# Two transformer layers with attention mixers, gated FFNs and modulated norms

A Trainium2 kernel in Tile, and a series of changes to it. Each change is traced through the code, then its result is given.

Weights arrive as a stream of [128, 1024] pieces through four `w32` buffers. ACT and DVE split each piece into a high and a low F32R part, and `mm3` accumulates three products per tile in PSUM. PSUM holds four `acc` banks, two `dense` slots and two `side` slots, and every matmul and transpose passes through `tc.keep_in_program_order`. Attention work is queued with `later` as closures, and `step` emits them between projection matmuls, so the emission order on PE is fixed by unit counts. ACT, DVE and Pool instructions that do not pass through it may be reordered when ready, and a tile's slot passes on only when all accesses to the tile are done.

## The inputs

The reference program's inputs, by name, type and shape:

~~~text
x: float32 [1, 256, 1024]
norm_mix: float32 [1, 1024]
norm_ffn: float32 [1, 1024]
norm_final: float32 [1024]
ffn_w_up: float32 [1, 1024, 5632]
ffn_conv_w: float32 [1, 3, 5632]
ffn_conv_b: float32 [1, 5632]
ffn_w_down: float32 [1, 2816, 1024]
moba_w_qkv: float32 [1, 1024, 3072]
moba_w_o: float32 [1, 1024, 1024]
rwkv_mu: float32 [0, 6, 1024]
rwkv_w_rkv: float32 [0, 3, 1024, 1024]
rwkv_w0: float32 [0, 1024]
rwkv_w1: float32 [0, 1024, 64]
rwkv_w2: float32 [0, 64, 1024]
rwkv_a0: float32 [0, 1024]
rwkv_a1: float32 [0, 1024, 64]
rwkv_a2: float32 [0, 64, 1024]
rwkv_g1: float32 [0, 1024, 160]
rwkv_g2: float32 [0, 160, 1024]
rwkv_k_k: float32 [0, 1024]
rwkv_k_a: float32 [0, 1024]
rwkv_r_k: float32 [0, 16, 64]
rwkv_gn_w: float32 [0, 1024]
rwkv_gn_b: float32 [0, 1024]
rwkv_w_o: float32 [0, 1024, 1024]
ssd_w_in: float32 [0, 1024, 5152]
ssd_conv_w: float32 [0, 4, 3072]
ssd_conv_b: float32 [0, 3072]
ssd_dt_bias: float32 [0, 32]
ssd_a_log: float32 [0, 32]
ssd_d: float32 [0, 32]
ssd_norm_w: float32 [0, 2048]
ssd_w_out: float32 [0, 2048, 1024]
conf_w_pw1: float32 [0, 1024, 2048]
conf_b_pw1: float32 [0, 2048]
conf_dw_w: float32 [0, 31, 1024]
conf_dw_b: float32 [0, 1024]
conf_ln_w: float32 [0, 1024]
conf_ln_b: float32 [0, 1024]
conf_w_pw2: float32 [0, 1024, 1024]
conf_b_pw2: float32 [0, 1024]
c_2: float32 [1, 1024]
w_mod_2: float32 [1, 1024, 9216]
b_mod_2: float32 [1, 9216]
g_ffn1_2: float32 [1, 1024]
w1_gate_2: float32 [1, 1024, 2816]
w1_up_2: float32 [1, 1024, 2816]
w1_down_2: float32 [1, 2816, 1024]
g_mix_2: float32 [1, 1024]
w_in_2: float32 [1, 1024, 3080]
b_f_2: float32 [1, 8]
g_q_2: float32 [1, 8, 64]
g_k_2: float32 [1, 8, 64]
w_o_2: float32 [1, 1024, 1024]
g_ffn2_2: float32 [1, 1024]
w2_gate_2: float32 [1, 1024, 2816]
w2_up_2: float32 [1, 1024, 2816]
w2_down_2: float32 [1, 2816, 1024]
~~~

## The kernel

This version passes the check below.

~~~python
from contextlib import ExitStack
import numpy as np
import concourse.bass as bass
import concourse.tile as tile
from concourse import mybir
from concourse.masks import make_identity
from concourse._compat import with_exitstack
F32 = mybir.dt.float32
F32R = mybir.dt.float32r
AF = mybir.ActivationFunctionType
ALU = mybir.AluOpType
AX = mybir.AxisListType
P = 128
T = 256
D = 1024
KT = D // P
NJ = 2816 // P
NPAIR = 8
PC = 1024
EPS = 1e-6
BIG = float(2.0**100)
def _stream():
    s = []
    for w in ("a", "b"):
        for p in range(NPAIR):
            s += [(w, "q", p), (w, "k", p)]
            if p == 2:
                s += [(w, "v", i) for i in range(4)]
            if p == V1_AFTER[w]:
                s += [(w, "v", i) for i in range(4, 8)]
        s += [(w, "o", p) for p in range(NPAIR)]
        for f in ("0", "1") if w == "a" else ("2",):
            for j in range(NJ):
                s += [(f, "g", j), (f, "u", j)]
                if j >= LAG:
                    s.append((f, "d", j - LAG))
            s += [(f, "d", j) for j in range(NJ - LAG, NJ)]
    return s
LAG = 3
V1_AFTER = {"a": 5, "b": 2}
PIECES = _stream()
NPIECES = len(PIECES)
PER_LOAD = 2
LOAD_AHEAD = 6
SPLIT_AHEAD = 4
SPLIT_DELAY = 100
SB_FOX = [0, 4, 1, 5, 2, 6, 3, 7]
VEC = {}
_off = 0
for _n, _w in (("nm", 8), ("nf", 8), ("nfin", 8), ("g1", 8), ("gm", 8), ("g2", 8), ("bmod", 72),
               ("gq", 4), ("gk", 4), ("cw0", 44), ("cw1", 44), ("cw2", 44), ("cb", 44), ("bf", 1)):
    VEC[_n] = (_off, _w)
    _off += _w
NVEC = _off
@with_exitstack
def block_kernel(ctx: ExitStack, tc: tile.TileContext, xT, vec, crep, wstream, wf, wmod, out):
    nc = tc.nc
    act, dve, pool, pe = nc.scalar, nc.vector, nc.gpsimd, nc.tensor
    const = ctx.enter_context(tc.tile_pool(name="const", bufs=1))
    work = ctx.enter_context(tc.tile_pool(name="work", bufs=2))
    wpool = ctx.enter_context(tc.tile_pool(name="wpool", bufs=3))
    psum = ctx.enter_context(tc.tile_pool(name="psum", bufs=2, space=bass.MemoryType.PSUM))
    uid = [0]
    def nm(s):
        uid[0] += 1
        return f"{s}_{uid[0]}"
    def ctile(shape, name, dt=F32):
        return const.tile(shape, dt, tag=name, name=name)
    def small(tag, shape, bufs=2):
        return work.tile(shape, F32, tag=tag, name=nm(tag), bufs=bufs)
    def dense_bank():
        return psum.tile([P, 512], F32, tag="dense", name=nm("dense"), bufs=2)
    def side_bank():
        return psum.tile([P, 512], F32, tag="side", name=nm("side"), bufs=2)
    def acc_bank(i):
        return psum.tile([P, 512], F32, tag=f"acc{i}", name=nm("acc"), bufs=1)
    def wt(n=512):
        return work.tile([P, 512], F32, tag="w", name=nm("w"), bufs=7)[:, 0:n]
    def pt(n=384):
        return work.tile([P, 384], F32R, tag="pt", name=nm("pt"), bufs=8)[:, 0:n]
    def f32(ap):
        return ap.bitcast(F32)
    def mm(o, lhsT, rhs, start=False, stop=False):
        tc.keep_in_program_order(pe.matmul(o, lhsT, rhs, start=start, stop=stop, skip_group_check=True))
    def mm3(o, sh, sl, mh, ml, start=False, stop=False):
        mm(o, sh, mh, start=start)
        mm(o, sh, ml)
        mm(o, sl, mh, stop=stop)
    def transpose(o, i):
        n = i.shape[0]
        tc.keep_in_program_order(pe.transpose(o, i, ident[0:n, 0:n]))
    side = []
    def later(n, fn):
        side.append([n, fn])
    def step(n):
        for t in side:
            t[0] -= n
        while True:
            due = [t for t in side if t[0] <= 0]
            if not due:
                return
            side.remove(due[0])
            due[0][1]()
    def hurry():
        step(max(1, min(t[0] for t in side)))
    vecs = ctile([P, NVEC], "vecs")
    nc.sync.dma_start(vecs, vec)
    x = ctile([P, KT, T], "x")
    nc.sync.dma_start(x[:, 0:4], xT[:, 0:4])
    def vcol(name, i=0, n=1):
        o = VEC[name][0] + i
        return vecs[:, o : o + n]
    index_of = {pc: i for i, pc in enumerate(PIECES)}
    raw, hi, lo = {}, {}, {}
    state = {"loaded": 0, "split": 0}
    def load_to(i):
        while state["loaded"] <= min(i, NPIECES - 1):
            n = state["loaded"]
            k = min(PER_LOAD, NPIECES - n)
            t = wpool.tile([P, PER_LOAD * PC], F32, tag="w32", name=nm("w32"), bufs=4)
            nc.sync.dma_start(t[:, : k * PC], wstream[:, n * PC : (n + k) * PC])
            for i_ in range(k):
                raw[PIECES[n + i_]] = t[:, i_ * PC : (i_ + 1) * PC]
            state["loaded"] += k
    def split_to(i):
        while state["split"] <= min(i, NPIECES - 1):
            pc = PIECES[state["split"]]
            load_to(state["split"])
            pr = tc.cur_priority
            tc.cur_priority = pr + SPLIT_DELAY
            h = wpool.tile([P, PC], F32R, tag="wh", name=nm("wh"), bufs=6)
            l = wpool.tile([P, PC], F32R, tag="wl", name=nm("wl"), bufs=6)
            act.copy(h, raw[pc])
            dve.tensor_tensor(out=l, in0=raw[pc], in1=f32(h), op=ALU.subtract)
            tc.cur_priority = pr
            hi[pc], lo[pc] = h, l
            state["split"] += 1
    def weights(pc):
        i = index_of[pc]
        load_to(i + LOAD_AHEAD)
        split_to(i + SPLIT_AHEAD)
        return hi[pc], lo[pc]
    load_to(1)
    nc.sync.dma_start(x[:, 4:8], xT[:, 4:8])
    load_to(3)
    wfs = ctile([P, KT, 8], "wfs")
    act.dma_start(wfs, wf)
    def big(tag, dt):
        return const.tile([P, 1536], dt, tag=tag, name=nm(tag), bufs=1)
    vh, vl = [None, None], [None, None]
    def v_alloc():
        for i in range(2):
            for lst, tag in ((vh, "va" if i == 0 else "vb"), (vl, "vc" if i == 0 else "vd")):
                lst[i] = big(tag, F32R).rearrange("p (t a f) -> p t a f", t=2, a=4)
                pool.memset(f32(lst[i][:, :, :, 64:128]), 0.0)
    ident = ctile([P, P], "ident")
    make_identity(nc, ident)
    identr = ctile([P, P], "identr", F32R)
    dve.tensor_copy(identr, ident)
    ones = ctile([P, P], "ones")
    pool.memset(ones, 1.0)
    mhalf = ctile([P, 8], "mhalf")
    pool.memset(mhalf, -0.5)
    cmask = ctile([P, T], "cmask")
    pool.memset(cmask, 0.0)
    pool.affine_select(out=cmask[:, P:T], in_=cmask[:, P:T], compare_op=ALU.is_ge,
                       fill=BIG, base=0, pattern=[[-1, P]], channel_multiplier=1)
    tmp = wt(P)
    pool.memset(tmp, 0.0)
    pool.affine_select(out=tmp, in_=tmp, compare_op=ALU.is_gt,
                       fill=-BIG, base=0, pattern=[[1, P]], channel_multiplier=-1)
    smask = ctile([P, P], "smask", F32R)
    dve.tensor_copy(smask, tmp)
    tmp2 = wt(T)
    pool.memset(tmp2, -1.0)
    pool.affine_select(out=tmp2[:, 0:P], in_=tmp2[:, 0:P], compare_op=ALU.is_ge,
                       fill=0.0, base=0, pattern=[[-1, P]], channel_multiplier=1)
    ntri = ctile([P, T], "ntri", F32R)
    dve.tensor_copy(ntri, tmp2)
    ctri = ctile([P, P], "ctri")
    pool.memset(ctri, 1.0)
    pool.affine_select(out=ctri, in_=ctri, compare_op=ALU.is_ge,
                       fill=0.0, base=0, pattern=[[1, P]], channel_multiplier=-1)
    hsel = ctile([P, 2], "hsel")
    pool.memset(hsel, 1.0)
    pool.affine_select(out=hsel[:, 0:1], in_=hsel[:, 0:1], compare_op=ALU.is_ge,
                       fill=0.0, base=63, pattern=[[0, 1]], channel_multiplier=-1)
    pool.affine_select(out=hsel[:, 1:2], in_=hsel[:, 1:2], compare_op=ALU.is_ge,
                       fill=0.0, base=-64, pattern=[[0, 1]], channel_multiplier=1)
    tmp3 = wt(8)
    pool.memset(tmp3, 0.0)
    for b in (0, -32):
        pool.affine_select(out=tmp3, in_=tmp3, compare_op=ALU.not_equal, fill=1.0, base=b,
                           pattern=[[-1, 8]], channel_multiplier=1)
    fsel = ctile([P, 8], "fsel", F32R)
    dve.tensor_copy(fsel, tmp3)
    ftr = ctile([P, T], "ftr", F32R)
    pool.memset(f32(ftr), 0.0)
    lf40 = ctile([P, 2, 40], "lf40")
    pool.memset(lf40, 0.0)
    gf2 = ctile([P, KT, 2], "gf2")
    pool.memset(gf2[:, :, 0], 1.0)
    pool.tensor_tensor(out=gf2[:, :, 1], in0=vcol("nfin", 0, 8), in1=vcol("nfin", 0, 8), op=ALU.mult)
    hh = ctile([P, KT, T + 2], "hh", F32R)
    hl = ctile([P, KT, T + 2], "hl", F32R)
    osto = ctile([P, 2, NPAIR, T], "osto", F32R)
    modacc = ctile([P, 72], "modacc")
    mod = ctile([P, 72], "mod")
    cst = {}
    mstate = {"loaded": 0, "done": 0}
    def mod_start(limit):
        mstate["limit"] = limit
        cst["c"] = big("vd", F32)[:, 0:D]
        act.dma_start(cst["c"], crep)
        act.activation(cst["c"], cst["c"], AF.Silu)
    def mod_load(to):
        while mstate["loaded"] < min(to, mstate["limit"]):
            i = mstate["loaded"]
            raw[("m", i)] = big(("va", "vb", "vc")[i % 3], F32)[:, 0:D]
            nc.sync.dma_start(raw[("m", i)], wmod[:, i])
            mstate["loaded"] += 1
    def mod_steps(j, j0, j1, total):
        if not j0 <= j <= j1:
            return
        n = j1 - j0 + 1
        for _ in range((j - j0 + 1) * total // n - (j - j0) * total // n):
            i = mstate["done"]
            mod_load(i + 3)
            tc.keep_in_program_order(
                dve.scalar_tensor_tensor(out=raw[("m", i)], in0=raw[("m", i)], scalar=1.0, in1=cst["c"],
                                         op0=ALU.mult, op1=ALU.mult, accum_out=modacc[:, i : i + 1]))
            mstate["done"] += 1
    def mod_vectors(s, gname):
        o = 24 * s
        dve.tensor_tensor(out=mod[:, o : o + 16], in0=modacc[:, o : o + 16],
                          in1=vcol("bmod", o, 16), op=ALU.add)
        a = ctile([P, 8], f"ga{s}")
        dve.scalar_tensor_tensor(out=a, in0=mod[:, o + 8 : o + 16], scalar=1.0, in1=vcol(gname, 0, 8),
                                 op0=ALU.add, op1=ALU.mult)
        return a, mod[:, o : o + 8]
    def mod_gate(s, f):
        o = 24 * s + 16
        dve.tensor_tensor(out=mod[:, o : o + 8], in0=modacc[:, o : o + 8],
                          in1=vcol("bmod", o, 8), op=ALU.add)
        g = ctile([P, 8], f"gate{s}")
        dve.tensor_scalar(g, mod[:, o : o + 8], 1.0, f, op0=ALU.add, op1=ALU.mult)
        return g
    def rstd(s):
        u = small("nu", [P, 2])
        dve.tensor_scalar(u, s, 1.0 / D, EPS, op0=ALU.mult, op1=ALU.add)
        r = small("nr", [P, 2])
        pool.tensor_tensor(out=r, in0=u, in1=mhalf[:, 0:2], op=ALU.pow)
        return r
    def spread_start(rs):
        dg = wt(T).rearrange("p (i q) -> p i q", i=2)
        for i in range(2):
            dve.tensor_scalar(dg[:, i], ones, rs[:, i : i + 1], None, op0=ALU.mult)
        return dg
    def spread_end(dg):
        r = side_bank()
        for i in range(2):
            transpose(r[:, i * P : (i + 1) * P], dg[:, i])
        row = small("row", [P, T])
        act.copy(row, r[:, 0:T])
        return row
    def raw_tile(k, g):
        act.activation(hh[:, k, 0:T], x[:, k], AF.Copy, scale=g[:, k : k + 1])
        dve.scalar_tensor_tensor(out=hl[:, k, 0:T], in0=x[:, k], scalar=g[:, k : k + 1],
                                 in1=f32(hh[:, k, 0:T]), op0=ALU.mult, op1=ALU.subtract)
    def apply_norm(row, g, shift):
        for k in range(KT):
            t = wt(T)
            dve.scalar_tensor_tensor(out=t, in0=x[:, k], scalar=g[:, k : k + 1], in1=row,
                                     op0=ALU.mult, op1=ALU.mult)
            if shift is None:
                act.copy(hh[:, k, 0:T], t)
                dve.tensor_tensor(out=hl[:, k, 0:T], in0=t, in1=f32(hh[:, k, 0:T]), op=ALU.subtract)
            else:
                act.activation(hh[:, k, 0:T], t, AF.Identity, bias=shift[:, k : k + 1])
                dve.scalar_tensor_tensor(out=hl[:, k, 0:T], in0=t, scalar=shift[:, k : k + 1],
                                         in1=f32(hh[:, k, 0:T]), op0=ALU.add, op1=ALU.subtract)
    def begin(g, shift, units, final_g=None):
        n = T if shift is None else T + 2
        if shift is not None:
            for i in range(2):
                act.copy(hh[:, :, T + i], shift)
                dve.tensor_tensor(out=hl[:, :, T + i], in0=shift, in1=f32(hh[:, :, T + i]), op=ALU.subtract)
        sb = side_bank()
        rows_, sq = [], []
        if final_g is None:
            total = wt(T)
            act.activation(total, x[:, 0], AF.Square)
            for k in range(1, KT):
                q = wt(T)
                act.activation(q, x[:, k], AF.Square)
                pool.tensor_tensor(out=total, in0=total, in1=q, op=ALU.add)
        def tiny(k):
            q = wt(T)
            act.activation(q, x[:, k], AF.Square)
            sq.append(q)
        def sums():
            if final_g is None:
                for i in range(2):
                    mm(sb[:, i : i + 1], total[:, i * P : (i + 1) * P], ones[:, 0:1], start=(i == 0), stop=True)
                dg = spread_start(rstd(sb[:, 0:2]))
                later(7, lambda: finish(dg, None))
                return
            s1 = sb[:, 0:4].rearrange("p (i n) -> p i n", i=2)
            r1 = rstd(s1[:, :, 0])
            u2 = small("u2", [P, 2], 1)
            dve.tensor_tensor(out=u2, in0=r1, in1=r1, op=ALU.mult)
            dve.tensor_tensor(out=u2, in0=s1[:, :, 1], in1=u2, op=ALU.mult)
            r2 = rstd(u2)
            r12 = small("r12", [P, 2], 1)
            dve.tensor_tensor(out=r12, in0=r2, in1=r1, op=ALU.mult)
            dg = spread_start(r12)
            later(10, lambda: finish(dg, spread_start(r1)))
        def finish(dg, dg1):
            rows_.append(spread_end(dg))
            if dg1 is not None:
                rows_.append(spread_end(dg1))
        if final_g is None:
            later(18, sums)
        us, banks = [], []
        for i, unit in enumerate(units):
            bs = [acc_bank(2 * i), acc_bank(2 * i + 1)] if i < 2 else [dense_bank(), dense_bank()]
            ws = [weights(pc) for pc in unit]
            for k in range(KT):
                if final_g is not None and i == 0:
                    tiny(k)
                c = slice(k * P, (k + 1) * P)
                for s in range(2):
                    mm3(bs[s][:, 0:n], ws[s][0][:, c], ws[s][1][:, c], hh[:, k, 0:n], hl[:, k, 0:n],
                        start=(k == 0), stop=(k == KT - 1))
                if final_g is not None and i == 0 and k > 0:
                    for kk in (k - 1, k) if k == KT - 1 else (k - 1,):
                        for t in range(2):
                            mm(sb[:, 2 * t : 2 * t + 2], sq[kk][:, t * P : (t + 1) * P], gf2[:, kk],
                               start=(kk == 0 and t == 0), stop=(kk == KT - 1))
                step(2)
            if final_g is not None and i == 0:
                sums()
            banks.append(bs)
        while not rows_:
            hurry()
        apply_norm(rows_[0], g, shift)
        for bs in banks:
            u = wt()
            for s in range(2):
                h = u[:, s * T : (s + 1) * T]
                dve.tensor_tensor(out=h, in0=bs[s][:, 0:T], in1=rows_[0], op=ALU.mult)
                if shift is not None:
                    c = small("wsh", [P, 1])
                    dve.tensor_copy(c, bs[s][:, T : T + 1])
                    act.activation(h, h, AF.Identity, bias=c)
            us.append(u)
        if final_g is not None:
            cst["row"] = rows_[1]
        return us
    def add_to_x(acc, gate, then=None):
        for m in range(KT):
            a = acc[m // 2][:, (m % 2) * T : (m % 2) * T + T]
            if gate is None:
                dve.tensor_tensor(out=x[:, m], in0=a, in1=x[:, m], op=ALU.add)
            else:
                dve.scalar_tensor_tensor(out=x[:, m], in0=a, scalar=gate[:, m : m + 1], in1=x[:, m],
                                         op0=ALU.mult, op1=ALU.add)
            if m % 2:
                then(m - 1)
                then(m)
    def proj_back(acc, pc, ah, al, first, last):
        wh, wl = weights(pc)
        for m in range(KT):
            o = acc[m // 2][:, (m % 2) * T : (m % 2) * T + T]
            c = slice(m * P, (m + 1) * P)
            mm3(o, wh[:, c], wl[:, c], ah, al, start=(first and m % 2 == 0), stop=last)
            step(1)
    def one_tile(b, s, pc):
        wh, wl = weights(pc)
        for k in range(KT):
            c = slice(k * P, (k + 1) * P)
            mm3(b[:, s * T : (s + 1) * T], wh[:, c], wl[:, c], hh[:, k, 0:T], hl[:, k, 0:T],
                start=(k == 0 and s == 0), stop=(k == KT - 1))
            step(1)
    def two_tiles(b, pa, pb):
        one_tile(b, 0, pa)
        one_tile(b, 1, pb)
    def ffn(f, g, shift, per_unit, final_g=None):
        us = begin(g, shift, [((f, "g", j), (f, "u", j)) for j in range(3)], final_g)
        pend = {}
        for j in range(NJ):
            if j < len(us):
                b = us[j]
            else:
                b = dense_bank() if j % 2 else side_bank()
                two_tiles(b, (f, "g", j), (f, "u", j))
            w = wt()
            sg, a = w[:, 0:T], w[:, T : 2 * T]
            ah, al = pt(T), pt(T)
            if f == "0":
                cc = wt().rearrange("p (s t) -> p s t", s=2)
                for s in range(2):
                    act.activation(cc[:, s], b[:, s * T : (s + 1) * T], AF.Identity,
                                   bias=vcol("cb", s * NJ + j), scale=vcol("cw2", s * NJ + j))
                for s in range(2):
                    for tap in (1, 2):
                        dve.scalar_tensor_tensor(
                            out=cc[:, s, tap:], in0=b[:, s * T : (s + 1) * T - tap],
                            scalar=vcol(f"cw{2 - tap}", s * NJ + j), in1=cc[:, s, tap:],
                            op0=ALU.mult, op1=ALU.add)
                act.activation(sg, cc[:, 0], AF.Silu)
                dve.tensor_tensor(out=a, in0=sg, in1=cc[:, 1], op=ALU.mult)
            else:
                act.activation(sg, b[:, 0:T], AF.Silu)
                dve.tensor_tensor(out=a, in0=b[:, T : 2 * T], in1=sg, op=ALU.mult)
            act.copy(ah, a)
            dve.tensor_tensor(out=al, in0=a, in1=f32(ah), op=ALU.subtract)
            per_unit(j)
            pend[j] = (ah, al)
            if j == LAG:
                acc = [acc_bank(i) for i in range(4)]
            if j >= LAG:
                proj_back(acc, (f, "d", j - LAG), *pend.pop(j - LAG), first=(j == LAG), last=False)
        for j in range(NJ - LAG, NJ):
            proj_back(acc, (f, "d", j), *pend.pop(j), first=False, last=(j == NJ - 1))
        return acc
    def v_chunk(w, c):
        bs = [dense_bank(), dense_bank()]
        for i in range(4):
            wh, wl = weights((w, "v", 4 * c + i))
            for t in range(2):
                b = bs[t]
                tk = slice(t * P, (t + 1) * P)
                for k in (2 * i, 2 * i + 1):
                    r = slice((k % 2) * 512, (k % 2) * 512 + 512)
                    mm(b, hh[:, k, tk], wh[:, r], start=(k == 0))
                    mm(b, hh[:, k, tk], wl[:, r])
                    mm(b, hl[:, k, tk], wh[:, r], stop=(k == KT - 1))
                    step(2)
        for t in range(2):
            src = bs[t].rearrange("p (a s f) -> p a s f", a=4, s=2)
            for s in range(2):
                oh = vh[c][:, t, :, s * 128 : s * 128 + 64]
                ol = vl[c][:, t, :, s * 128 : s * 128 + 64]
                act.copy(oh, src[:, :, s])
                dve.tensor_tensor(out=ol, in0=src[:, :, s], in1=f32(oh), op=ALU.subtract)
    def qk_tiles():
        return (work.tile([P, 2, T], F32R, tag="qkh", name=nm("qkh"), bufs=2),
                work.tile([P, 2, T], F32R, tag="qkl", name=nm("qkl"), bufs=2))
    def qk_plain(b, scale, done):
        qh, ql = qk_tiles()
        act.activation(qh[:, 0], b[:, 0:T], AF.Copy, scale=scale)
        act.copy(qh[:, 1], b[:, T : 2 * T])
        dve.scalar_tensor_tensor(out=ql[:, 0], in0=b[:, 0:T], scalar=scale, in1=f32(qh[:, 0]),
                                 op0=ALU.mult, op1=ALU.subtract)
        dve.tensor_tensor(out=ql[:, 1], in0=b[:, T : 2 * T], in1=f32(qh[:, 1]), op=ALU.subtract)
        later(8, lambda: done((qh, ql)))
    def qk_normed(b, fp, gq, gk, done):
        qk = work.tile([P, 512], F32, tag="qk32", name=nm("qk32"), bufs=1)
        sq = work.tile([P, 512], F32, tag="qsq", name=nm("qsq"), bufs=1)
        act.activation(sq, b, AF.Square)
        act.copy(qk, b)
        def sums():
            s = side_bank()
            for c in range(4):
                mm(s[:, 2 * c : 2 * c + 2], sq[:, c * P : (c + 1) * P], hsel, start=(c == 0), stop=True)
            u = small("hu", [P, 8])
            dve.tensor_scalar(u, s[:, 0:8], 1.0 / 64, EPS, op0=ALU.mult, op1=ALU.add)
            r = small("hr", [P, 8])
            pool.tensor_tensor(out=r, in0=u, in1=mhalf, op=ALU.pow)
            re = sq.rearrange("p (c f) -> p c f", c=8)
            dve.tensor_copy(re, r.unsqueeze(2).to_broadcast([P, 8, 64]))
            later(11, lambda: finish(re))
        def finish(re):
            rb = side_bank()
            for c in range(4):
                transpose(rb[:, c * P : (c + 1) * P], re[:, 2 * c : 2 * c + 2].rearrange("p a b -> p (a b)"))
            for i, g in ((0, gq), (1, gk)):
                dve.scalar_tensor_tensor(out=qk[:, i * T : (i + 1) * T], in0=qk[:, i * T : (i + 1) * T],
                                         scalar=g[:, fp : fp + 1], in1=rb[:, i * T : (i + 1) * T],
                                         op0=ALU.mult, op1=ALU.mult)
            qh, ql = qk_tiles()
            qf, lf = (t.rearrange("p a b -> p (a b)") for t in (qh, ql))
            act.copy(qf, qk)
            dve.tensor_tensor(out=lf, in0=qk, in1=f32(qf), op=ALU.subtract)
            later(8, lambda: done((qh, ql)))
        later(6, sums)
    def rows(s):
        return slice(64 * s, 64 * s + 64)
    att = {"n": 0, "late": False}
    def score_bank():
        if att["late"]:
            return dense_bank()
        att["n"] += 1
        return acc_bank(att["n"] % 4)
    def prob_bank():
        if att["late"]:
            return side_bank()
        att["n"] += 1
        return acc_bank(att["n"] % 4)
    def softmax_scores(qk):
        qh, ql = qk
        bs = [score_bank(), score_bank()]
        for t, (o, n) in enumerate(((0, P), (P, T))):
            tk = slice(t * P, (t + 1) * P)
            for i, (sq, sk) in enumerate(((qh, qh), (qh, ql), (ql, qh))):
                for s in range(2):
                    r = rows(s)
                    mm(bs[s][:, o : o + n], sq[r, 0, tk], sk[r, 1, 0:n], start=(t == 0 and i == 0), stop=(i == 2))
        return bs
    def softmax_probs(b, fq=None, fk=None):
        if fk is not None:
            mm(b[:, 0:P], fk, ftr[:, 0:P])
            mm(b[:, P:384], fk, ftr[:, 0:T], stop=True)
        sm = work.tile([P, 384], F32, tag="pr", name=nm("pr"), bufs=4)
        mn = small("mn", [P, 2], 4)
        for t, (o, n) in enumerate(((0, P), (P, T))):
            dve.tensor_tensor_reduce(sm[:, o : o + n], b[:, o : o + n], cmask[:, T - n : T], 1.0, 3.0e38,
                                     ALU.add, ALU.min, mn[:, t : t + 1])
        if fq is not None:
            mz = small("mz", [P, 2], 4)
            pool.tensor_tensor(out=mz, in0=mn, in1=fq, op=ALU.subtract)
            mn = small("mn2", [P, 2], 4)
            pool.tensor_tensor(out=mn, in0=mz, in1=fq, op=ALU.add)
        sums = small("sums", [P, 2], 4)
        for t, (o, n) in enumerate(((0, P), (P, T))):
            act.activation(sm[:, o : o + n], sm[:, o : o + n], AF.Exp, bias=mn[:, t : t + 1], scale=-1.0,
                           accum_out=sums[:, t : t + 1])
        rs = small("rs", [P, 2], 4)
        dve.reciprocal(rs, sums)
        for t, (o, n) in enumerate(((0, P), (P, T))):
            dve.tensor_scalar(sm[:, o : o + n], sm[:, o : o + n], rs[:, t : t + 1], None, op0=ALU.mult)
        return sm
    def split384(src):
        ph, pl = pt(), pt()
        act.copy(ph, src)
        dve.tensor_tensor(out=pl, in0=src, in1=f32(ph), op=ALU.subtract)
        return ph, pl
    def probs_transposed(prs):
        bs = [prob_bank() for _ in prs]
        for b, pr in zip(bs, prs):
            for i in range(3):
                transpose(b[:, i * P : (i + 1) * P], pr[:, i * P : (i + 1) * P])
        return [split384(b[:, 0:384]) for b in bs]
    def stick_scores(qk):
        qh, ql = qk
        bs = [score_bank(), score_bank()]
        for t, (o, n, q0) in enumerate(((0, T, 0), (T, P, P))):
            tk = slice(t * P, (t + 1) * P)
            for i, (sk, sq) in enumerate(((qh, qh), (qh, ql), (ql, qh))):
                for s in range(2):
                    r = rows(s)
                    mm(bs[s][:, o : o + n], sk[r, 1, tk], sq[r, 0, q0:T], start=(t == 0 and i == 0))
        out_ = []
        for b in bs:
            mm(b[:, 0:P], identr, smask)
            mm(b[:, T:384], identr, smask)
        for b in bs:
            az = wt(384)
            act.activation(az, b[:, 0:384], AF.Abs)
            act.activation(az, az, AF.Exp, scale=-1.0)
            act.activation(az, az, AF.Ln, bias=1.0)
            dve.scalar_tensor_tensor(out=az, in0=b[:, 0:384], scalar=0.0, in1=az, op0=ALU.max, op1=ALU.add)
            sh, sl = (work.tile([P, 384], F32R, tag="sp", name=nm("sp"), bufs=4) for _ in range(2))
            act.copy(sh, az)
            dve.tensor_tensor(out=sl, in0=az, in1=f32(sh), op=ALU.subtract)
            out_.append((b, (sh, sl)))
        return out_
    def stick_weights(scs):
        for b, v in scs:
            for u in v:
                mm(b[:, 0:384], ntri[:, 0:P], u)
                mm(b[:, P : 2 * P], ntri[:, P : 2 * P], u[:, T:384], stop=(u is v[1]))
        out_ = []
        for b, _ in scs:
            w = wt(384)
            act.activation(w, b[:, 0:384], AF.Exp)
            out_.append(split384(w))
        return out_
    def attend(pts, pair):
        c, a = pair // 4, pair % 4
        b = side_bank()
        for s, (ph, pl) in enumerate(pts):
            cs = slice(64 * s, 64 * s + 128)
            mm3(b[:, 0:T], vh[c][:, 0, a, cs], vl[c][:, 0, a, cs], ph[:, 0:T], pl[:, 0:T], start=(s == 0))
            mm3(b[:, P:T], vh[c][:, 1, a, cs], vl[c][:, 1, a, cs], ph[:, T:384], pl[:, T:384], stop=(s == 1))
        oh, ol = osto[:, 0, pair], osto[:, 1, pair]
        act.copy(oh, b[:, 0:T])
        dve.tensor_tensor(out=ol, in0=b[:, 0:T], in1=f32(oh), op=ALU.subtract)
    def attention(w, g, shift, order, qk_fn, score_fn, prob_fn, wait, have, extra=None):
        att["late"] = False
        ready, busy, scored, done = {}, [], set(), set()
        have.discard("v0")
        have.discard("v1")
        def launch():
            p = len(scored)
            if busy or p not in ready:
                return
            if not have.issuperset(wait[p][1]) or (p >= 6 and not att["late"]):
                later(2, launch)
                return
            qk = ready.pop(p)
            busy.append(p)
            sc = score_fn(p, qk)
            scored.add(p)
            later(wait[p][0], lambda: middle(p, sc))
        def middle(p, sc):
            pts = prob_fn(p, sc)
            later(wait[p][2], lambda: last(p, pts))
            busy.pop()
            launch()
        def last(p, pts):
            if f"v{order[p] // 4}" not in have:
                later(4, lambda: last(p, pts))
                return
            attend(pts, order[p])
            done.add(p)
        def chain(p, b):
            while p >= 2 and p - 2 not in scored:
                hurry()
            qk_fn(p, b, lambda qk: (ready.update({p: qk}), launch()))
        us = begin(g, shift, [((w, "q", p), (w, "k", p)) for p in range(3)])
        for p in range(2):
            chain(p, us[p])
        v_chunk(w, 0)
        have.add("v0")
        if extra is not None:
            extra()
        for p in range(2, NPAIR):
            if p < len(us):
                b = us[p]
            else:
                b = dense_bank()
                two_tiles(b, (w, "q", p), (w, "k", p))
            chain(p, b)
            if p == V1_AFTER[w]:
                v_chunk(w, 1)
                have.add("v1")
        while 5 not in scored or busy:
            hurry()
        att["late"] = True
        acc = [acc_bank(i) for i in range(4)]
        for o in range(NPAIR):
            while o not in done:
                hurry()
            proj_back(acc, (w, "o", o), osto[:, 0, order[o]], osto[:, 1, order[o]], first=(o == 0), last=(o == 7))
        return acc
    def moba(g):
        return attention(
            "a", g, None, list(range(NPAIR)),
            lambda p, b, done: qk_plain(b, -0.125, done),
            lambda p, qk: [softmax_probs(b) for b in softmax_scores(qk)],
            lambda p, prs: probs_transposed(prs),
            [(15, (), 8)] * NPAIR, set())
    def forget_prefix(fq, ready):
        wfh = work.tile([P, KT, 8], F32R, tag="wfh", name="wfh", bufs=1)
        wfl = work.tile([P, KT, 8], F32R, tag="wfl", name="wfl", bufs=1)
        act.copy(wfh, wfs)
        dve.tensor_tensor(out=wfl, in0=wfs, in1=f32(wfh), op=ALU.subtract)
        b = side_bank()
        for k in range(KT):
            mm3(b[0:8, 0:T], wfh[:, k], wfl[:, k], hh[:, k, 0:T], hl[:, k, 0:T], start=(k == 0), stop=(k == KT - 1))
        y = small("row", [P, T])[0:8]
        e = wt(T)[0:8]
        bf = vcol("bf")[0:8]
        act.activation(e, b[0:8, 0:T], AF.Abs, bias=bf)
        dve.tensor_scalar(y, b[0:8, 0:T], bf, 0.0, op0=ALU.add, op1=ALU.min)
        act.activation(e, e, AF.Exp, scale=-1.0)
        act.activation(e, e, AF.Ln, bias=1.0)
        dve.tensor_tensor(out=y, in0=y, in1=e, op=ALU.subtract)
        def turn():
            t = side_bank()
            for i in range(2):
                transpose(t[:, 8 * i : 8 * i + 8], y[:, i * P : (i + 1) * P])
            for c in (0, 32):
                dve.tensor_copy(lf40[:, :, c : c + 8], t[:, 0:16].rearrange("p (i h) -> p i h", i=2))
            later(4, cumulate)
        def cumulate():
            f = side_bank()
            mm(f[:, 0:8], ctri, lf40[:, 0, 0:8], start=True, stop=True)
            mm(f[:, 8:16], ones, lf40[:, 0, 0:8])
            mm(f[:, 8:16], ctri, lf40[:, 1, 0:8], stop=True)
            dve.tensor_copy(fq.rearrange("p i h -> p (i h)"), f[:, 0:16])
            g = side_bank()
            mm(g[0:40, 0:P], lf40[:, 0], ctri, start=True)
            mm(g[0:40, P:T], lf40[:, 0], ones)
            mm(g[0:40, P:T], lf40[:, 1], ctri, stop=True)
            th = work.tile([40, T], F32R, tag="fth", name="fth", bufs=1)
            act.copy(th, g[0:40, 0:T])
            act.copy(ftr[0:8], g[0:8, 0:T])
            dve.tensor_tensor(out=ftr[32:40], in0=g[32:40, 0:T], in1=f32(th[32:40]), op=ALU.subtract)
            later(5, ready)
        later(12, turn)
    def mixer(g, shift):
        gq = ctile([P, 4], "gqs")
        dve.tensor_scalar(gq, vcol("gq", 0, 4), -0.125, None, op0=ALU.mult)
        gk = vcol("gk", 0, 4)
        fq = small("fq", [P, 2, 8], 1)
        have = set()
        def qk_fn(p, b, done):
            h = SB_FOX[p]
            if h < 4:
                qk_plain(b, 0.125, done)
            else:
                qk_normed(b, h - 4, gq, gk, done)
        def score_fn(p, qk):
            h = SB_FOX[p]
            if h < 4:
                return stick_scores(qk)
            bs = softmax_scores(qk)
            hs = [2 * (h - 4) + s for s in range(2)]
            return [softmax_probs(bs[s], fq[:, :, hs[s]], fsel[:, hs[s] : hs[s] + 1].to_broadcast([P, P]))
                    for s in range(2)]
        def prob_fn(p, sc):
            return stick_weights(sc) if SB_FOX[p] < 4 else probs_transposed(sc)
        wait = [(18, (), 10) if h < 4 else (18, ("f",), 8) for h in SB_FOX]
        return attention("b", g, shift, SB_FOX, qk_fn, score_fn, prob_fn, wait, have,
                         lambda: forget_prefix(fq, lambda: have.add("f")))
    for k in range(KT):
        raw_tile(k, vcol("nm", 0, 8))
    v_alloc()
    acc = moba(vcol("nm", 0, 8))
    add_to_x(acc, None, lambda m: raw_tile(m, vcol("nf", 0, 8)))
    mod_start(64)
    acc = ffn("0", vcol("nf", 0, 8), None, lambda j: mod_steps(j, 2, 18, 16))
    ga, shift = mod_vectors(0, "g1")
    gfg = ctile([P, 8], "gfg")
    dve.tensor_tensor(out=gfg, in0=ga, in1=vcol("nfin", 0, 8), op=ALU.mult)
    add_to_x(acc, None, lambda m: raw_tile(m, gfg))
    def unit_of_ffn1(j):
        mod_steps(j, 3, 21, 48)
        if 4 <= j < 4 + KT:
            dve.scalar_tensor_tensor(out=x[:, j - 4], in0=x[:, j - 4], scalar=vcol("nfin", j - 4), in1=cst["row"],
                                     op0=ALU.mult, op1=ALU.mult)
    acc = ffn("1", gfg, shift, unit_of_ffn1, vcol("nfin", 0, 8))
    gate = mod_gate(0, 0.5)
    ga, shift = mod_vectors(1, "gm")
    add_to_x(acc, gate, lambda m: raw_tile(m, ga))
    v_alloc()
    tc.keep_in_program_order(act.preload_act_table_set("natural_log_exp_and_others"))
    acc = mixer(ga, shift)
    gate = mod_gate(1, 1.0)
    ga2, shift = mod_vectors(2, "g2")
    add_to_x(acc, gate, lambda m: raw_tile(m, ga2))
    mod_start(72)
    acc = ffn("2", ga2, shift, lambda j: mod_steps(j, 3, 18, 8))
    gate = mod_gate(2, 0.5)
    add_to_x(acc, gate, lambda m: nc.sync.dma_start(out[:, m - 1 : m + 1], x[:, m - 1 : m + 1]) if m % 2 else None)
def _feat(v):
    return np.ascontiguousarray(v.reshape(-1, P).T)
def _cols(w, c0):
    return w[:, c0 : c0 + P].reshape(KT, P, P).transpose(1, 0, 2).reshape(P, PC)
def layout(inputs):
    g = {k: np.asarray(v) for k, v in inputs.items()}
    xT = np.ascontiguousarray(g["x"][0].T.reshape(KT, P, T).transpose(1, 0, 2))
    cw = g["ffn_conv_w"][0]
    bf = np.zeros((P, 1), np.float32)
    bf[0:8, 0] = g["b_f_2"][0]
    vec = np.concatenate(
        [_feat(g["norm_mix"][0]), _feat(g["norm_ffn"][0]), _feat(g["norm_final"]), _feat(g["g_ffn1_2"][0]),
         _feat(g["g_mix_2"][0]), _feat(g["g_ffn2_2"][0]), _feat(g["b_mod_2"][0]), _feat(g["g_q_2"][0].reshape(-1)),
         _feat(g["g_k_2"][0].reshape(-1)), _feat(cw[0]), _feat(cw[1]), _feat(cw[2]), _feat(g["ffn_conv_b"][0]), bf],
        axis=1)
    crep = np.ascontiguousarray(np.broadcast_to(g["c_2"][0], (P, D)))
    wqkv, wo = g["moba_w_qkv"][0], g["moba_w_o"][0]
    win, wo2 = g["w_in_2"][0], g["w_o_2"][0]
    up0 = g["ffn_w_up"][0]
    ff = {
        "0": (up0[:, : NJ * P], up0[:, NJ * P :], g["ffn_w_down"][0]),
        "1": (g["w1_gate_2"][0], g["w1_up_2"][0], g["w1_down_2"][0]),
        "2": (g["w2_gate_2"][0], g["w2_up_2"][0], g["w2_down_2"][0]),
    }
    def vpiece(w, c0, i):
        return w[2 * i * P : (2 * i + 2) * P, c0 : c0 + 512].reshape(2, P, 512).transpose(1, 0, 2).reshape(P, PC)
    def piece(pc):
        w, kind, i = pc
        if w == "a":
            if kind == "v":
                return vpiece(wqkv, 2 * D + 512 * (i // 4), i % 4)
            if kind == "o":
                return wo[i * P : (i + 1) * P]
            return _cols(wqkv, (0 if kind == "q" else D) + i * P)
        if w == "b":
            if kind == "v":
                return vpiece(win, 1024 + 1536 * (i // 4), i % 4)
            h = SB_FOX[i]
            if kind == "o":
                return wo2[h * P : (h + 1) * P]
            base = (0 if kind == "q" else 512) + (h * P if h < 4 else 1536 + (h - 4) * P)
            return _cols(win, base)
        gate, up, down = ff[w]
        if kind == "d":
            return down[i * P : (i + 1) * P]
        return _cols(gate if kind == "g" else up, i * P)
    ws = np.empty((P, NPIECES * PC), np.float32)
    for n, pc in enumerate(PIECES):
        ws[:, n * PC : (n + 1) * PC] = piece(pc)
    wf = np.ascontiguousarray(win[:, 3072:3080].reshape(KT, P, 8).transpose(1, 0, 2))
    wmod = np.ascontiguousarray(g["w_mod_2"][0].T.reshape(72, P, D).transpose(1, 0, 2))
    return {"xT": xT, "vec": np.ascontiguousarray(vec), "crep": crep, "wstream": ws, "wf": wf, "wmod": wmod}
def kernel(**inputs):
    import concourse.bacc as _bacc
    import concourse.tile as _tile
    from concourse import mybir as _mybir
    from concourse.bass_utils import run_bass_kernel_spmd as _run
    nc = _bacc.Bacc("TRN2", target_bir_lowering=False, num_devices=1)
    arrays, args = {}, []
    for name, a in layout(inputs).items():
        arrays[f"in_{name}_dram"] = a
        args.append(nc.dram_tensor(f"in_{name}_dram", a.shape, _mybir.dt.from_np(a.dtype), kind="ExternalInput").ap())
    args.append(nc.dram_tensor("out_0_dram", (P, KT, T), _mybir.dt.float32, kind="ExternalOutput").ap())
    with _tile.TileContext(nc) as tc:
        block_kernel(tc, *args)
    r = _run(nc, [arrays], core_ids=[0])
    got = r.results[0]["out_0_dram"]
    return np.ascontiguousarray(got.transpose(2, 1, 0).reshape(1, T, D))
~~~

## The check

Each version is built for the chip and then run in the instruction-level simulator with its race detector on. The run must end, and the outputs must be finite and agree with the reference within bounds. A version can fail by a data race (a PSUM bank conflict among them), a semaphore race, a deadlock, NaN or inf, wrong values, a read of memory that it has not written, or a refusal by the build. The simulator fills memory that was never written with NaN and refuses most reads of bytes that still belong to an earlier tile. Tile gives a tile its slot at its first write; tiles of one tag take their slots in the order in which the code first writes them, while other ready work may be reordered; a deadlock over slots is found when the kernel is built.

## Change 1, to the kernel above

~~~diff
--- before.py
+++ after.py
@@ -439,11 +439,9 @@
                     step(2)
         for t in range(2):
             src = bs[t].rearrange("p (a s f) -> p a s f", a=4, s=2)
-            for s in range(2):
-                oh = vh[c][:, t, :, s * 128 : s * 128 + 64]
-                ol = vl[c][:, t, :, s * 128 : s * 128 + 64]
-                act.copy(oh, src[:, :, s])
-                dve.tensor_tensor(out=ol, in0=src[:, :, s], in1=f32(oh), op=ALU.subtract)
+            oh, ol = (v[c][:, t].rearrange("p a (s f) -> p a s f", s=3)[:, :, 0:3:2] for v in (vh, vl))
+            act.copy(oh, src)
+            dve.tensor_tensor(out=ol, in0=src, in1=f32(oh), op=ALU.subtract)
     def qk_tiles():
         return (work.tile([P, 2, T], F32R, tag="qkh", name=nm("qkh"), bufs=2),
                 work.tile([P, 2, T], F32R, tag="qkl", name=nm("qkl"), bufs=2))
@@ -657,7 +655,7 @@
         wfl = work.tile([P, KT, 8], F32R, tag="wfl", name="wfl", bufs=1)
         act.copy(wfh, wfs)
         dve.tensor_tensor(out=wfl, in0=wfs, in1=f32(wfh), op=ALU.subtract)
-        b = side_bank()
+        b = dense_bank()
         for k in range(KT):
             mm3(b[0:8, 0:T], wfh[:, k], wfl[:, k], hh[:, k, 0:T], hl[:, k, 0:T], start=(k == 0), stop=(k == KT - 1))
         y = small("row", [P, T])[0:8]
~~~

The change evacuates each bank in v_chunk with one act.copy and one subtract over a strided view covering both heads, and moves b in forget_prefix from side_bank to dense_bank. Two things are to be checked: whether the s=3 view with 0:3:2 addresses exactly the columns the two slices addressed in vh and vl, and whether a dense slot is released before forget_prefix first writes b.

`big` returns [P, 1536] and `v_alloc` views it with t=2 and a=4, so f spans 192 columns. The removed slices `s * 128 : s * 128 + 64` named columns 0–63 and 128–191. With `s=3` the 192 columns form three groups of 64, and `0:3:2` takes groups 0 and 2, which are the same columns. `src` is [P, 4, 2, 64], and so are `oh` and `ol`, so head 0 meets group 0 and head 1 meets group 2, in `vh` and `vl` alike. Columns 64–127 keep the zeros of `pool.memset`.

The `dense` tag has two slots, and `v_chunk("b", 0)` takes both. Each bank is read by `act.copy(oh, src)` and by the subtract. Both wait for that bank's matmuls, which are emitted before `extra()` calls `forget_prefix`, and for nothing that PE does afterwards. The first bank's slot therefore passes to `b` before the k=0 `mm3`. The readers of `b`, the Abs activation and `dve.tensor_scalar(y, ...)`, follow its matmuls directly, so the two tiles of chunk 1 get their slots in turn.

Verdict: it passes the check.

Result: the version passed the check.

## Change 2, to the kernel above

~~~diff
--- before.py
+++ after.py
@@ -425,7 +425,7 @@
             proj_back(acc, (f, "d", j), *pend.pop(j), first=False, last=(j == NJ - 1))
         return acc
     def v_chunk(w, c):
-        bs = [dense_bank(), dense_bank()]
+        bs = [side_bank() if c == 0 else dense_bank(), side_bank()]
         for i in range(4):
             wh, wl = weights((w, "v", 4 * c + i))
             for t in range(2):
~~~

The change has v_chunk take both accumulators from side_bank for chunk 0, and one from dense_bank and one from side_bank for chunk 1. Two things are to be checked: whether every side_bank tile written by closures that step(2) runs inside v_chunk(w, 0) can get a slot before bs is evacuated, and whether closures inside v_chunk(w, 1) can proceed on the one remaining side slot.

The `side` tag has two slots. In mixer "a", once `begin` has returned and while `att["late"]` is False, only `attend` writes a side tile from a closure, and `last` postpones it until `"v0"` is in `have`, after chunk 0. In mixer "b" `SB_FOX[1]` is 4, so `chain(1, us[1])` calls `qk_normed`, which queues `later(6, sums)`. Three calls of `step(2)` make it due. By then t=0 with k=0, 1 has written `bs[0]` and t=1 with k=0 has written `bs[1]`, so both slots are held. `sums` then emits matmuls into `s = side_bank()`, which needs a third.

Thirteen of the chunk's 16 iterations are still to come, and `mm` keeps their matmuls behind those into `s`. The banks are freed only by `act.copy(oh, src[:, :, s])` and the subtract, which wait for the matmuls at k=7. So `s` waits for `bs`, `bs` for those matmuls, and those matmuls for `s`.

In chunk 1 one side slot stays free, and each closure tile is read out by ACT or DVE instructions emitted before the next one's matmuls. PE has already stopped in mixer "b"'s chunk 0.

Verdict: it deadlocks.

Result: the version deadlocked.

~~~text
DeadlockException: Deadlock detected!
Tile vd_1290_8333 (needed by I-8334, InstDMACopy from kernel.py::214) is waiting for a slot of tag 'vd' of pool 'const' (bufs=1); all of that tag's slots are held by vd_968_6551.
Tile vb_1377_8804 (needed by I-8805, InstDMACopy from kernel.py::220) is waiting for a slot of tag 'vb' of pool 'const' (bufs=1); all of that tag's slots are held by vb_967_6549.
Tile vc_1378_8806 (needed by I-8807, InstDMACopy from kernel.py::220) is waiting for a slot of tag 'vc' of pool 'const' (bufs=1); all of that tag's slots are held by vc_966_6547.
Tile va_1379_8808 (needed by I-8809, InstDMACopy from kernel.py::220) is waiting for a slot of tag 'va' of pool 'const' (bufs=1); all of that tag's slots are held by va_965_6545.
[cut]
~~~

## Change 3, to the kernel above

~~~diff
--- before.py
+++ after.py
@@ -37,14 +37,16 @@
             s += [(f, "d", j) for j in range(NJ - LAG, NJ)]
     return s
 LAG = 3
-V1_AFTER = {"a": 5, "b": 2}
+V1_AFTER = {"a": 7, "b": 7}
 PIECES = _stream()
 NPIECES = len(PIECES)
 PER_LOAD = 2
 LOAD_AHEAD = 6
 SPLIT_AHEAD = 4
-SPLIT_DELAY = 100
-SB_FOX = [0, 4, 1, 5, 2, 6, 3, 7]
+SPLIT_DELAY = 200
+FIRST = 4
+HALVES = set(PIECES)
+SB_FOX = [0, 1, 2, 3, 4, 5, 6, 7]
 VEC = {}
 _off = 0
 for _n, _w in (("nm", 8), ("nf", 8), ("nfin", 8), ("g1", 8), ("gm", 8), ("g2", 8), ("bmod", 72),
@@ -104,21 +106,31 @@
     def hurry():
         step(max(1, min(t[0] for t in side)))
     vecs = ctile([P, NVEC], "vecs")
-    nc.sync.dma_start(vecs, vec)
     x = ctile([P, KT, T], "x")
-    nc.sync.dma_start(x[:, 0:4], xT[:, 0:4])
+    nc.sync.dma_start(vecs[:, 0:8], vec[:, 0:8])
+    nc.sync.dma_start(x[:, 0:2], xT[:, 0:2])
     def vcol(name, i=0, n=1):
         o = VEC[name][0] + i
         return vecs[:, o : o + n]
     index_of = {pc: i for i, pc in enumerate(PIECES)}
     raw, hi, lo = {}, {}, {}
     state = {"loaded": 0, "split": 0}
+    def first_load(t, n):
+        for h in (0, PC // 2):
+            for o in (h, h + PC):
+                nc.sync.dma_start(t[:, o : o + PC // 2], wstream[:, n * PC + o : n * PC + o + PC // 2])
+            if n == 0 and h == 0:
+                nc.sync.dma_start(x[:, 2:4], xT[:, 2:4])
+                nc.sync.dma_start(x[:, 4:8], xT[:, 4:8])
     def load_to(i):
         while state["loaded"] <= min(i, NPIECES - 1):
             n = state["loaded"]
             k = min(PER_LOAD, NPIECES - n)
             t = wpool.tile([P, PER_LOAD * PC], F32, tag="w32", name=nm("w32"), bufs=4)
-            nc.sync.dma_start(t[:, : k * PC], wstream[:, n * PC : (n + k) * PC])
+            if n < FIRST:
+                first_load(t, n)
+            else:
+                nc.sync.dma_start(t[:, : k * PC], wstream[:, n * PC : (n + k) * PC])
             for i_ in range(k):
                 raw[PIECES[n + i_]] = t[:, i_ * PC : (i_ + 1) * PC]
             state["loaded"] += k
@@ -127,11 +139,13 @@
             pc = PIECES[state["split"]]
             load_to(state["split"])
             pr = tc.cur_priority
-            tc.cur_priority = pr + SPLIT_DELAY
+            n = 2 if state["split"] < FIRST or pc in HALVES else 1
+            tc.cur_priority = pr + SPLIT_DELAY * (state["split"] >= FIRST)
             h = wpool.tile([P, PC], F32R, tag="wh", name=nm("wh"), bufs=6)
             l = wpool.tile([P, PC], F32R, tag="wl", name=nm("wl"), bufs=6)
-            act.copy(h, raw[pc])
-            dve.tensor_tensor(out=l, in0=raw[pc], in1=f32(h), op=ALU.subtract)
+            for c in (slice(i_ * PC // n, (i_ + 1) * PC // n) for i_ in range(n)):
+                act.copy(h[:, c], raw[pc][:, c])
+                dve.tensor_tensor(out=l[:, c], in0=raw[pc][:, c], in1=f32(h[:, c]), op=ALU.subtract)
             tc.cur_priority = pr
             hi[pc], lo[pc] = h, l
             state["split"] += 1
@@ -140,9 +154,8 @@
         load_to(i + LOAD_AHEAD)
         split_to(i + SPLIT_AHEAD)
         return hi[pc], lo[pc]
-    load_to(1)
-    nc.sync.dma_start(x[:, 4:8], xT[:, 4:8])
     load_to(3)
+    nc.sync.dma_start(vecs[:, 8:NVEC], vec[:, 8:NVEC])
     wfs = ctile([P, KT, 8], "wfs")
     act.dma_start(wfs, wf)
     def big(tag, dt):
@@ -279,7 +292,7 @@
                 act.activation(hh[:, k, 0:T], t, AF.Identity, bias=shift[:, k : k + 1])
                 dve.scalar_tensor_tensor(out=hl[:, k, 0:T], in0=t, scalar=shift[:, k : k + 1],
                                          in1=f32(hh[:, k, 0:T]), op0=ALU.add, op1=ALU.subtract)
-    def begin(g, shift, units, final_g=None):
+    def begin(g, shift, units, final_g=None, wait=22, then=None):
         n = T if shift is None else T + 2
         if shift is not None:
             for i in range(2):
@@ -302,7 +315,8 @@
             if final_g is None:
                 for i in range(2):
                     mm(sb[:, i : i + 1], total[:, i * P : (i + 1) * P], ones[:, 0:1], start=(i == 0), stop=True)
-                dg = spread_start(rstd(sb[:, 0:2]))
+                cst["r"] = rstd(sb[:, 0:2])
+                dg = spread_start(cst["r"])
                 later(7, lambda: finish(dg, None))
                 return
             s1 = sb[:, 0:4].rearrange("p (i n) -> p i n", i=2)
@@ -314,13 +328,13 @@
             r12 = small("r12", [P, 2], 1)
             dve.tensor_tensor(out=r12, in0=r2, in1=r1, op=ALU.mult)
             dg = spread_start(r12)
-            later(10, lambda: finish(dg, spread_start(r1)))
+            later(14, lambda: finish(dg, spread_start(r1)))
         def finish(dg, dg1):
             rows_.append(spread_end(dg))
             if dg1 is not None:
                 rows_.append(spread_end(dg1))
         if final_g is None:
-            later(18, sums)
+            later(wait, sums)
         us, banks = [], []
         for i, unit in enumerate(units):
             bs = [acc_bank(2 * i), acc_bank(2 * i + 1)] if i < 2 else [dense_bank(), dense_bank()]
~~~

The change moves the second v_chunk after pair 7, orders SB_FOX sequentially, halves the splits and first loads, and retimes vecs, x and begin's delayed steps. Two things are to be checked: whether the qk32 and qsq tiles of consecutive qk_normed pairs can share one slot when finish is emitted later, and whether first_load and the split slices write every column of w32, wh and wl that is read.

Pairs 4 to 7 of mixer "b" are now normed in a row. One `two_tiles` gives 16 units, while `finish` comes 6 + 11 = 17 units after its `chain`, so pair p+1 emits its writes to `qsq` and `qk32` one unit before pair p's `finish`. Those writes wait without holding ACT, which is not kept in program order. For pairs 4 and 5, `finish` stands on PE behind one `mm3` into the `dense` bank of pair p+2, whose slot came from pair p's bank, already copied out. For pair 6 it stands behind matmuls into `bs[0]` of `v_chunk("b", 1)`, in pair 6's slot; `bs[1]` comes later. The transposes then free `qsq`, and `act.copy(qf, qk)` with the subtract frees `qk32`. The later second `v_chunk` also makes pairs 4 and 5 hold four `pt` tiles each until `"v1"`; `launch` refuses `p >= 6` before `att["late"]`, so the eight slots suffice.

`first_load` runs for n = 0 and 2 with o = 0, 1024, 512, 1536, each 512 wide: all 2048 columns of `w32`. At n = 0 it also loads `x[:, 2:4]` and `x[:, 4:8]`, beside the earlier `x[:, 0:2]`. `HALVES` holds every piece, so each split uses slices 0:512 and 512:1024, all 1024 columns of `wh` and `wl`. `vecs` is loaded as 0:8 and 8:NVEC.

Verdict: it passes the check.

Result: the version passed the check.

## Change 4, to the kernel above

~~~diff
--- before.py
+++ after.py
@@ -37,14 +37,16 @@
             s += [(f, "d", j) for j in range(NJ - LAG, NJ)]
     return s
 LAG = 3
-V1_AFTER = {"a": 5, "b": 2}
+V1_AFTER = {"a": 7, "b": 7}
 PIECES = _stream()
 NPIECES = len(PIECES)
 PER_LOAD = 2
 LOAD_AHEAD = 6
 SPLIT_AHEAD = 4
-SPLIT_DELAY = 100
-SB_FOX = [0, 4, 1, 5, 2, 6, 3, 7]
+SPLIT_DELAY = 200
+FIRST = 4
+HALVES = set(PIECES)
+SB_FOX = [0, 1, 2, 3, 4, 5, 6, 7]
 VEC = {}
 _off = 0
 for _n, _w in (("nm", 8), ("nf", 8), ("nfin", 8), ("g1", 8), ("gm", 8), ("g2", 8), ("bmod", 72),
~~~

The change sets V1_AFTER to 7 for both mixers, makes SB_FOX sequential, raises SPLIT_DELAY to 200 and adds two unused constants. Two things are to be checked: whether the eight pt slots suffice for pairs whose attend waits on v1, and whether each qk_normed's single qk32 and qsq slots can be released to the next pair given when finish is emitted.

`split384` makes two `pt` tiles per head, so a pair takes four and eight slots hold two pairs. In both mixers `order[p] // 4` is 1 for pairs 4 to 7, and `last` postpones their `attend` until `"v1"`, after `chain(7, ...)` and the second `v_chunk`. `launch` refuses `p >= 6` while `att["late"]` is False, so only pairs 4 and 5 hold `pt` tiles across that wait: eight. Pairs 0 to 3 need only `"v0"`, and their `last` falls due 8 or 10 units after `middle`, while the next `middle` is 15 or 18 away, so their slots are free in time.

Pairs 4 to 7 of mixer "b" are normed. `finish` comes 17 units after `chain` and `two_tiles` gives 16, so the next pair's writes are emitted one unit earlier. They wait for `qsq` and `qk32` while ACT takes other ready work. Between those writes and `finish`, PE gets only matmuls into the next `dense` tile, in the slot of the finishing pair's own bank, already read. Its transposes release `qsq`; `act.copy(qf, qk)` and the subtract release `qk32`, so the waiting writes proceed.

Verdict: it passes the check.

Result: the version passed the check.

## Change 5, on top of change 1

~~~diff
--- before.py
+++ after.py
@@ -425,7 +425,7 @@
             proj_back(acc, (f, "d", j), *pend.pop(j), first=False, last=(j == NJ - 1))
         return acc
     def v_chunk(w, c):
-        bs = [dense_bank(), dense_bank()]
+        bs = [side_bank() if c == 0 else dense_bank(), side_bank()]
         for i in range(4):
             wh, wl = weights((w, "v", 4 * c + i))
             for t in range(2):
~~~

The change has v_chunk take both accumulators from side_bank for chunk 0, and a dense_bank and a side_bank for chunk 1, while forget_prefix keeps its dense_bank. Two things are to be checked: whether one remaining side slot serves the closures run during v_chunk(w, 1), and whether the sums and finish closures of qk_normed run during v_chunk(w, 0) can get side slots before bs is released.

Chunk 1 holds one `side` slot through `bs[1]` and leaves one. In mixer "a" its closures write side tiles only in `attend`; in mixer "b" `attend`, `turn` and `cumulate` do. Each tile's readers are emitted before the next tile's first matmul: `cumulate` copies `f` into `fq` before `g` is written. None of those readers waits for the chunk's banks, so one slot turns over and this place holds.

Chunk 0 holds both side slots. In mixer "b" `SB_FOX[1]` is 4, so pair 1 goes through `qk_normed` with `later(6, sums)`, due at the third `step(2)`. The iterations before it are t=0 with k=0, 1 and t=1 with k=0, so `bs[0]` and `bs[1]` are both written. `sums` then emits `mm` into a third side tile, `s`.

`mm` keeps PE in program order, so the matmuls of the 13 remaining iterations stand behind it. `act.copy(oh, src)` and the subtract, which alone free `bs`, wait for the k=7 matmuls among them. Two slots are held, `s` waits for one, and the matmuls that would lead to a release wait for `s`: the circle closes before `finish` is reached.

Verdict: it deadlocks.

Result: the version deadlocked.

~~~text
DeadlockException: Deadlock detected!
Tile vd_1290_8317 (needed by I-8318, InstDMACopy from kernel.py::214) is waiting for a slot of tag 'vd' of pool 'const' (bufs=1); all of that tag's slots are held by vd_968_6543.
Tile vb_1377_8788 (needed by I-8789, InstDMACopy from kernel.py::220) is waiting for a slot of tag 'vb' of pool 'const' (bufs=1); all of that tag's slots are held by vb_967_6541.
Tile vc_1378_8790 (needed by I-8791, InstDMACopy from kernel.py::220) is waiting for a slot of tag 'vc' of pool 'const' (bufs=1); all of that tag's slots are held by vc_966_6539.
Tile va_1379_8792 (needed by I-8793, InstDMACopy from kernel.py::220) is waiting for a slot of tag 'va' of pool 'const' (bufs=1); all of that tag's slots are held by va_965_6537.
[cut]
~~~

## Change 6, on top of change 1

~~~diff
--- before.py
+++ after.py
@@ -425,7 +425,7 @@
             proj_back(acc, (f, "d", j), *pend.pop(j), first=False, last=(j == NJ - 1))
         return acc
     def v_chunk(w, c):
-        bs = [dense_bank(), dense_bank()]
+        bs = [side_bank(), side_bank() if c == 0 and w == "a" else dense_bank()]
         for i in range(4):
             wh, wl = weights((w, "v", 4 * c + i))
             for t in range(2):
~~~

The change gives v_chunk one side_bank and one dense_bank, except for chunk 0 of mixer "a", which takes two side_bank tiles. Two things are to be checked: whether no closure that step(2) runs during mixer "a"'s chunk 0 needs a side slot, and whether qk_normed's sums and finish can complete on the single side slot left during mixer "b"'s v_chunk calls.

`v_chunk("a", 0)` takes both `side` slots. Mixer "a"'s closures during it call `softmax_scores`, `probs_transposed` and `last`. While `att["late"]` is False, `score_bank` and `prob_bank` return `acc_bank` tiles, so only `attend` would write a side tile. `last` reaches `attend` only with `"v0"` in `have`, and `have.add("v0")` follows the return of `v_chunk(w, 0)`. No closure asks for a side slot there, and the evacuation is emitted before the first `attend`.

In mixer "b", chunk 0 gives one side slot to `bs[0]` and leaves one. Pair 1's `later(6, sums)` is due at the third `step(2)`; `s` takes the free slot, and its one reader, `dve.tensor_scalar(u, s[:, 0:8], ...)`, waits for no later matmul. `later(11, ...)` brings `finish` at the ninth of 16 steps, where `rb` takes the slot `s` left and two `dve.scalar_tensor_tensor` read it out. Chunk 1 follows `chain(2, ...)`, whose `SB_FOX[2]` is 1, a `qk_plain` pair, so neither closure runs there. The tiles of `attend`, `turn` and `cumulate` use the slot one after another, each with its readers emitted before the next. Mixer "a"'s chunk 1 also leaves one side slot, and there `attend` alone uses it.

Verdict: it passes the check.

Result: the version passed the check.

## Change 7, on top of change 1

~~~diff
--- before.py
+++ after.py
@@ -655,7 +655,7 @@
         wfl = work.tile([P, KT, 8], F32R, tag="wfl", name="wfl", bufs=1)
         act.copy(wfh, wfs)
         dve.tensor_tensor(out=wfl, in0=wfs, in1=f32(wfh), op=ALU.subtract)
-        b = dense_bank()
+        b = side_bank()
         for k in range(KT):
             mm3(b[0:8, 0:T], wfh[:, k], wfl[:, k], hh[:, k, 0:T], hl[:, k, 0:T], start=(k == 0), stop=(k == KT - 1))
         y = small("row", [P, T])[0:8]
~~~

The change returns forget_prefix's accumulator b from dense_bank to side_bank, keeping the merged strided evacuation in v_chunk. Two things are to be checked: whether the side_bank tiles first written before b have all their readers emitted ahead of the matmuls into b, and whether the following dense_bank tiles in attention still get slots from v_chunk's banks once those are evacuated.

In mixer "b" four `side` tiles are first written before `b`: `sb` and `r` in `begin`, `s` and `rb` in `v_chunk("b", 0)`. `rstd` reads `sb` and `act.copy(row, r[:, 0:T])` reads `r`, both emitted in `begin`, which loops `while not rows_`. Pair 1's `sums` is due at the third `step(2)` of the chunk and emits the one read of `s`. Its `finish` is due at the ninth of 16 and emits the two `dve.scalar_tensor_tensor` that read `rb`. No step runs between the chunk's end and `extra()`, so all readers stand ahead of the matmuls into `b`, and none of them waits for PE work behind it.

The two `dense` banks of chunk 0 are read by `act.copy(oh, src)` and the subtract, which wait on PE only for the chunk's own matmuls. The next `dense` tiles are the two of `v_chunk("b", 1)`, one slot each, then the banks of pairs 3 to 7. Those are read at `chain` by `qk_plain` or `qk_normed`. Normed pairs are two `two_tiles` apart, 32 units against 17 until `finish`, so `qk32` is free and each bank passes on.

Verdict: it passes the check.

Result: the version passed the check.

## Change 8, on top of change 4

~~~diff
--- before.py
+++ after.py
@@ -58,6 +58,15 @@
 def block_kernel(ctx: ExitStack, tc: tile.TileContext, xT, vec, crep, wstream, wf, wmod, out):
     nc = tc.nc
     act, dve, pool, pe = nc.scalar, nc.vector, nc.gpsimd, nc.tensor
+    class InOrder:
+        def __init__(self, engine):
+            self.engine = engine
+        def __getattr__(self, name):
+            f = getattr(self.engine, name)
+            if name == "dma_start":
+                return f
+            return lambda *a, **k: tc.keep_in_program_order(f(*a, **k))
+    act, dve = InOrder(act), InOrder(dve)
     const = ctx.enter_context(tc.tile_pool(name="const", bufs=1))
     work = ctx.enter_context(tc.tile_pool(name="work", bufs=2))
     wpool = ctx.enter_context(tc.tile_pool(name="wpool", bufs=3))
~~~

The change wraps act and dve so that every instruction except dma_start issued through them is kept in program order. Two things are to be checked: whether split_to's writes can wait for wh and wl slots without holding back work that releases them, and whether each qk_normed write to qk32 and qsq can get its slot from instructions ahead of it in engine order.

`weights` for piece i calls `split_to(i + SPLIT_AHEAD)`, so piece i+4 is split before piece i's matmuls are emitted. With six `wh` and six `wl` slots it takes those of piece i-2, whose matmuls were emitted earlier. The in-order `act.copy` of a split waits only for work ahead of it, and this place holds.

`SB_FOX` is sequential, so pairs 4 and 5 of mixer "b" are both normed. Between `chain(4, ...)` and `chain(5, ...)` lie 16 units, and pair 4's `finish` comes after 6 + 11 = 17. Pair 5's Square into `qsq` and `act.copy(qk, b)` are therefore emitted first, and pair 4's `finish` follows at pair 6's first `step(1)`.

The Square gets its slot, because pair 4's `re` is last read by transposes on PE. `act.copy(qk, b)` needs the single `qk32` slot, held by pair 4 until `act.copy(qf, qk)` has read it. On ACT that reader now stands behind the waiting write, and the subtract that also reads `qk` needs `qf`. The write waits for the read and the read for the write, so ACT stops, and the later splits with it.

Verdict: it deadlocks.

Result: the version deadlocked.

~~~text
DeadlockException: Deadlock detected!
Tile vd_1290_8333 (needed by I-8334, InstDMACopy from kernel.py::225) is waiting for a slot of tag 'vd' of pool 'const' (bufs=1); all of that tag's slots are held by vd_968_6551.
Tile vb_1377_8804 (needed by I-8805, InstDMACopy from kernel.py::231) is waiting for a slot of tag 'vb' of pool 'const' (bufs=1); all of that tag's slots are held by vb_967_6549.
Tile vc_1378_8806 (needed by I-8807, InstDMACopy from kernel.py::231) is waiting for a slot of tag 'vc' of pool 'const' (bufs=1); all of that tag's slots are held by vc_966_6547.
Tile va_1379_8808 (needed by I-8809, InstDMACopy from kernel.py::231) is waiting for a slot of tag 'va' of pool 'const' (bufs=1); all of that tag's slots are held by va_965_6545.
[cut]
~~~
